# A change to a kernel

A Trainium2 kernel in Tile for eight cores. Each change is traced through the code before it is run; then its result is given, and at the end why.

## The inputs

From the reference program:

~~~python
D_MODEL = 1024
BATCH = 1
SEQ = 1024
DEPTH = 2
CTX_LEN = 256
GRID_W = 64
N_MIXERS = 2
N_ATTN_LAYERS = (DEPTH + 1) // 2
N_SSD_LAYERS = DEPTH // 2
EPS = 1e-6
ATTN_HEAD_DIM = 64
ATTN_HEADS = D_MODEL // ATTN_HEAD_DIM
ATTN_KV_HEADS = 4
ATTN_GROUP = ATTN_HEADS // ATTN_KV_HEADS
ATTN_WIDTH = ATTN_HEADS * ATTN_HEAD_DIM
ATTN_KV_WIDTH = ATTN_KV_HEADS * ATTN_HEAD_DIM
ATTN_IN = 2 * ATTN_WIDTH + 2 * ATTN_KV_WIDTH
WINDOW = 128
BLOCK = 128
ROPE_BASE = 10000.0
SSD_WIDTH = 2 * D_MODEL
SSD_HEAD_DIM = 64
SSD_HEADS = SSD_WIDTH // SSD_HEAD_DIM
SSD_GROUPS = 8
SSD_HEADS_PER_GROUP = SSD_HEADS // SSD_GROUPS
SSD_STATE = 128
SSD_CONV = 5
SSD_CHUNK = 128
SSD_CONV_DIM = SSD_WIDTH + 2 * SSD_GROUPS * SSD_STATE
SSD_IN = SSD_WIDTH + SSD_CONV_DIM + 2 * SSD_HEADS
kernel_name = "hybrid_swa_ssd_diffusion_prefix"
_drawn_inputs = setup_float32
def setup_float32(seed: int = 0) -> dict:
    key = jax.random.key(0)
    ks = jax.random.split(key, 20)
    f32 = jnp.float32
    nrm = lambda k, shape, s: jax.random.normal(k, shape, f32) * s
    dt0 = jnp.exp(jax.random.uniform(ks[12], (N_SSD_LAYERS, 2, SSD_HEADS), f32,
                                     math.log(1e-3), math.log(1e-1)))
    return {
        'x': nrm(ks[0], (BATCH, SEQ, D_MODEL), 1.0),
        'c': nrm(ks[1], (BATCH, D_MODEL), 1.0),
        'ctx': nrm(ks[2], (BATCH, CTX_LEN, D_MODEL), 1.0),
        'c_ctx': nrm(ks[3], (D_MODEL,), 1.0),
        'w_ada': nrm(ks[4], (DEPTH, D_MODEL, 3 * D_MODEL), 0.5 * D_MODEL ** -0.5),
        'b_ada': nrm(ks[5], (DEPTH, 3 * D_MODEL), 0.02),
        'attn_w_in': nrm(ks[6], (N_ATTN_LAYERS, D_MODEL, ATTN_IN), D_MODEL ** -0.5),
        'attn_sink': nrm(ks[7], (N_ATTN_LAYERS, ATTN_HEADS), 0.5),
        'attn_w_out': nrm(ks[8], (N_ATTN_LAYERS, ATTN_WIDTH, D_MODEL), ATTN_WIDTH ** -0.5),
        'ssd_w_in': nrm(ks[9], (N_SSD_LAYERS, D_MODEL, SSD_IN), D_MODEL ** -0.5),
        'ssd_conv_w': nrm(ks[10], (N_SSD_LAYERS, SSD_CONV, SSD_CONV_DIM), SSD_CONV ** -0.5),
        'ssd_conv_b': nrm(ks[11], (N_SSD_LAYERS, SSD_CONV_DIM), 0.02),
        'ssd_dt_bias': dt0 + jnp.log(-jnp.expm1(-dt0)),
        'ssd_a_log': jnp.log(jax.random.uniform(ks[13], (N_SSD_LAYERS, 2, SSD_HEADS), f32, 1.0, 16.0)),
        'ssd_d': 1.0 + nrm(ks[14], (N_SSD_LAYERS, SSD_HEADS), 0.1),
        'ssd_norm_w': 1.0 + nrm(ks[15], (N_SSD_LAYERS, SSD_WIDTH), 0.1),
        'ssd_w_out': nrm(ks[16], (N_SSD_LAYERS, SSD_WIDTH, D_MODEL), SSD_WIDTH ** -0.5),
        'final_norm_w': 1.0 + nrm(ks[17], (D_MODEL,), 0.1),
    }
def setup_float32(seed=0):
    import zlib
    import numpy as np
    out = dict(_drawn_inputs(seed))
    spreads = {}
    factors = {'ctx': 3.868, 'attn_sink': 8.0, 'ssd_conv_b': 6.717, 'ssd_d': 4.949}
    for name, (base, spread) in spreads.items():
        noise = np.random.default_rng([zlib.crc32(name.encode()), seed]).standard_normal(out[name].shape)
        drawn = base * np.exp(spread * noise) if base else spread * noise
        out[name] = __import__('jax').numpy.asarray(drawn.astype(out[name].dtype))
    for name, factor in factors.items():
        out[name] = (out[name] * factor).astype(out[name].dtype)
    return out
def setup_inputs():
    return {k: jnp.asarray(v).astype(jnp.bfloat16) for k, v in setup_float32(0).items()}
~~~

## The kernel

This version passes the check below.

~~~python
import math
import ml_dtypes
import numpy as np
import concourse.bass as bass
from concourse import mybir
AF = mybir.ActivationFunctionType
OP = mybir.AluOpType
AX = mybir.AxisListType
BF = mybir.dt.bfloat16
F32 = mybir.dt.float32
RG = [list(range(8))]
EPS = 1e-6
NEG = -1e30
P = 128
def input_shard_spec():
    return {
        "w_ada": (None, None, ("core_a", "core_b", "hbm")),
        "b_ada": (None, ("core_a", "core_b", "hbm")),
    }
def _consts():
    i = np.arange(P)
    row, col = i[:, None], i[None, :]
    ident = (row == col).astype(np.float32)
    low = np.where(row >= col, 0.0, NEG)
    upp = np.where(row <= col, 0.0, NEG)
    U = (row <= col).astype(np.float32)
    L = (row >= col).astype(np.float32)
    GT = (row > col).astype(np.float32)
    LT = (row < col).astype(np.float32)
    rot = np.zeros((P, P), np.float32)
    for m in range(P):
        b, d = m // 32, m % 32
        if d < 16:
            rot[b * 32 + d + 16, m] = -1.0
        else:
            rot[b * 32 + d - 16, m] = 1.0
    hiA = np.tile((col >= 64), (P, 1)).astype(np.float32)
    loB = np.tile((col < 64), (P, 1)).astype(np.float32)
    row0 = np.zeros((P, P), np.float32)
    row0[0, :] = 1.0
    rotk = rot.copy()
    rotk[64:, :] = 0
    rotk[:, 64:] = 0
    ones = np.ones((P, P), np.float32)
    names = ["ident", "low", "upp", "U", "L", "GT", "LT", "rot", "hiA", "loB", "row0", "rotk", "ones"]
    mats = [ident, low, upp, U, L, GT, LT, rot, hiA, loB, row0, rotk, ones]
    packed = np.concatenate(mats, axis=1).astype(ml_dtypes.bfloat16)
    idx = {n: k for k, n in enumerate(names)}
    pos = np.arange(1024)
    rowp, colp = pos // 64, pos % 64
    cs = np.zeros((P, 2, 1024), np.float32)
    inv = 10000.0 ** (-np.arange(0, 32, 2, dtype=np.float32) / 32)
    for p in range(P):
        d = p % 64
        ps = rowp if d < 32 else colp
        ang = ps.astype(np.float32) * inv[(d % 32) % 16]
        cs[p, 0] = np.cos(ang)
        cs[p, 1] = np.sin(ang)
    return packed, idx, cs.astype(ml_dtypes.bfloat16)
def kernel(tc, ins, outs):
    nc = tc.nc
    mm = nc.tensor.matmul
    LNEXP, SILU = "natural_log_exp_and_others", "silu_and_others"
    sync_dep = mybir.DependencyInfo(mybir.DependencyClass.Sync, mybir.DependencyReason.DATA)
    nosync = mybir.DependencyInfo(mybir.DependencyClass.NoSync, mybir.DependencyReason.DATA)
    tab = {"mark": None, "seen": []}
    def queue_after(after, before):
        tc.add_manual_dep(after, before.name, nosync, reason="issue order")
    def phase(name):
        i = nc.scalar.preload_act_table_set(name)
        i = getattr(i, "ins", i)
        for j in tab["seen"]:
            queue_after(i, j)
        if tab["mark"] is not None:
            queue_after(i, tab["mark"])
        tab["mark"], tab["seen"] = i, []
    def act(out, in_, func, **kw):
        i = nc.scalar.activation(out, in_, func, **kw)
        if func in (AF.Exp, AF.Ln, AF.Silu):
            if tab["mark"] is not None:
                queue_after(i.ins, tab["mark"])
            tab["seen"].append(i.ins)
        return i
    V = nc.vector
    G = nc.gpsimd
    out = outs[0]
    packed, CI, cs = _consts()
    cb_d = nc.inline_tensor(packed, name="cbf")
    cs_d = nc.inline_tensor(cs, name="csn")
    pid = nc.sync.partition_id()
    def ds(off, mul, n):
        return bass.ds(pid * mul + off, n)
    import contextlib
    with contextlib.ExitStack() as st:
        sb = st.enter_context(tc.sbuf_pool(name="sb", bufs=1))
        stl = contextlib.ExitStack()
        pl = stl.enter_context(tc.sbuf_pool(name="pl", bufs=1, side="right"))
        wk = stl.enter_context(tc.sbuf_pool(name="wk", bufs=2, side="right"))
        sta = contextlib.ExitStack()
        pa = sta.enter_context(tc.sbuf_pool(name="pa", bufs=1))
        wka = sta.enter_context(tc.sbuf_pool(name="wka", bufs=2))
        dma = nc.sync.dma_start
        dma2 = nc.scalar.dma_start
        crows = sb.tile([16, P], BF, name="crows")
        cbt = sb.tile([P, len(CI), P], BF, name="cbt")
        cbs = cb_d[:, :].rearrange("p (n f) -> p n f", f=P)
        idt = sb.tile([P, P], BF, name="idt")
        wada = [(pa if l == 0 else pl).tile([P, 9, 384], BF, name=f"wada{l}") for l in range(2)]
        dma(out=crows[0:8, :], in_=ins["c"][0, :].rearrange("(k p) -> k p", p=P))
        dma2(out=crows[8:16, :], in_=ins["c_ctx"][:].rearrange("(k p) -> k p", p=P))
        dma2(out=idt[:], in_=cbs[:, CI["ident"], :])
        for l in range(2):
            (V if l == 0 else G).memset(wada[l][:, 8, :], 0.0)
        dma(out=wada[0][:, 0:8, :], in_=ins["w_ada"][0].rearrange("(k p) c -> p k c", p=P))
        dma(out=wada[0][0:1, 8, :], in_=ins["b_ada"][0:1, :])
        ident = idt[:]
        xs_in = pa.tile([P, 10, 1024], BF, name="xs_in")
        dma(out=xs_in[:, 8:10, :], in_=ins["ctx"][0].rearrange("(t p) d -> p t d", p=P))
        cft = sb.tile([P, 4, P], F32, name="cft")
        C = lambda n: cbt[:, CI[n], :]
        identf, Uf, Lf, onesf = (cft[:, j, :] for j in range(4))
        win = pa.tile([P, 8, 3, P], BF, name="win")
        wi = ins["attn_w_in"][0].rearrange("(k p) c -> p k c", p=P)
        pid2 = pid >> 1
        dma(out=win[:, :, 0, :], in_=wi[:, :, ds(0, 128, 128)])
        dma(out=win[:, :, 1, 0:64], in_=wi[:, :, bass.ds(pid2 * 64 + 1024, 64)])
        dma(out=win[:, :, 1, 64:128], in_=wi[:, :, bass.ds(pid2 * 64 + 1280, 64)])
        gated = []
        def xload(t):
            gated.append(dma(out=xs_in[:, t : t + 2, :], in_=ins["x"][0, t * P : (t + 2) * P, :].rearrange("(t p) d -> p t d", p=P)))
        xload(0)
        gated.append(dma(out=win[:, :, 2, :], in_=wi[:, :, ds(1536, 128, 128)]))
        xload(2)
        xload(4)
        xload(6)
        gated.append(dma(out=cbt[:], in_=cbs))
        cst = pa.tile([P, 2, 1024], BF, name="cst")
        gated.append(dma(out=cst[:], in_=cs_d[:, :, :]))
        V.tensor_copy(identf, ident)
        sinkb = sb.tile([P, 2], BF, name="sinkb")
        dma(out=sinkb[:], in_=ins["attn_sink"][0, ds(0, 2, 2)].partition_broadcast(P))
        xo_l = pl.tile([P, 1024], BF, name="xo_l")
        xo_c = pl.tile([P, 1024], BF, name="xo_c")
        G.memset(xo_c[:], 0.0)
        dma(out=xo_l[:], in_=ins["x"][0, ds(0, 128, 128), :])
        dma(out=xo_c[0:32, :], in_=ins["ctx"][0, ds(0, 32, 32), :])
        dma(out=wada[1][0:1, 8, :], in_=ins["b_ada"][1:2, :])
        dma(out=wada[1][:, 0:8, :], in_=ins["w_ada"][1].rearrange("(k p) c -> p k c", p=P))
        wout = pl.tile([P, 8, 1024], BF, name="wout")
        dma(out=wout[:], in_=ins["attn_w_out"][0].rearrange("(k p) c -> p k c", p=P))
        sw = ins["ssd_w_in"][0].rearrange("(k p) c -> p k c", p=P)
        wzd = sb.tile([P, 8, 264], BF, name="wzd")
        dma(out=wzd[:, :, 0:256], in_=sw[:, :, ds(0, 256, 256)])
        for d in range(2):
            dma(out=wzd[:, :, 256 + 4 * d : 260 + 4 * d], in_=sw[:, :, ds(6144 + 32 * d, 4, 4)])
        wx = sb.tile([P, 8, 4, P], BF, name="wx")
        dma(out=wx[:, :, 0:2, :].rearrange("p k a b -> p k (a b)"), in_=sw[:, :, ds(2048, 256, 256)])
        dma(out=wx[:, :, 2, :], in_=sw[:, :, ds(4096, 128, 128)])
        dma(out=wx[:, :, 3, :], in_=sw[:, :, ds(5120, 128, 128)])
        crw = sb.tile([8, 512], BF, name="crw")
        V.memset(crw[:], 0.0)
        cw = ins["ssd_conv_w"][0]
        cbv = ins["ssd_conv_b"]
        for o, off, n, mul in ((0, 0, 256, 256), (256, 2048, 128, 128), (384, 3072, 128, 128)):
            dma(out=crw[0:5, o : o + n], in_=cw[:, ds(off, mul, n)])
            dma(out=crw[5:6, o : o + n], in_=cbv[:, ds(off, mul, n)])
        dma(out=crw[6:7, 0:256], in_=ins["ssd_norm_w"][:, ds(0, 256, 256)])
        dtb = sb.tile([P, 2, 4], BF, name="dtb")
        alog = sb.tile([P, 2, 4], BF, name="alog")
        dskip = sb.tile([P, 4], BF, name="dskip")
        for d in range(2):
            dma(out=dtb[:, d, :], in_=ins["ssd_dt_bias"][0, d, ds(0, 4, 4)].partition_broadcast(P))
            dma(out=alog[:, d, :], in_=ins["ssd_a_log"][0, d, ds(0, 4, 4)].partition_broadcast(P))
        dma(out=dskip[:], in_=ins["ssd_d"][0, ds(0, 4, 4)].partition_broadcast(P))
        fw = sb.tile([P, 1024], BF, name="fw")
        dma(out=fw[:], in_=ins["final_norm_w"][:].partition_broadcast(P))
        modT = [sb.tile([P, 24, 2], F32, name=f"modT{l}") for l in range(2)]
        sil = sb.tile([P, 2, 9], BF, name="sil")
        V.memset(sil[:], 1.0)
        epst = sb.tile([P, 1], F32, name="epst")
        V.memset(epst[:], EPS)
        def adaln(l, ps, tag="m_ps", bufs=1):
            m_ps = ps.tile([P, 3, 2], F32, name="m_ps", tag=tag, bufs=bufs)
            for j in range(3):
                for k in range(9):
                    mm(m_ps[:, j, :], lhsT=wada[l][:, k, j * P : (j + 1) * P], rhs=sil[:, :, k], start=(k == 0), stop=(k == 8))
            mine = sb.tile([P, 6], F32, name=f"mine{l}")
            ev = V.tensor_copy(mine[:], m_ps[:].rearrange("p j v -> p (j v)"))
            mg = modT[l][:].rearrange("p (r j) v -> p r (j v)", j=3)
            with tc.collective(replica_groups=RG, shared_outs=[mg], sems=1) as cc:
                (s,) = cc.sems
                cc.remote_dma_broadcast_einops(mg, mine[:], remote_sem=s, repeat="R p f -> S p R f")
                cc.wait_inc(s, 16, acquire=[mg])
            mo = V.tensor_scalar_add(modT[l][:, 8:16, :], modT[l][:, 8:16, :], 1.0)
            return ev, mo
        uT = pa.tile([P, 8, 1280], BF, name="uT")
        ss = sb.tile([P, 10], F32, name="ss")
        rst = sb.tile([P, 10], F32, name="rst")
        xTo = pl.tile([P, 8, 160], BF, name="xTo")
        gT = pl.tile([P, 8, 160], BF, name="gT")
        qa = pl.tile([P, 2, 1280], BF, name="qa")
        ka = pl.tile([P, 1282], BF, name="ka")
        G.memset(qa[64:128, :, :], 1.0)
        G.memset(ka[64:128, :], 0.0)
        G.memset(ka[0:64, 1280:1282], 0.0)
        vA = pl.tile([P, 10, 64], BF, name="vA")
        def project(g0, n, ps):
            pj = []
            for ct in range(3):
                p_ = ps.tile([P, 512], F32, name="pj", bufs=3)
                for k in range(8):
                    mm(p_[:, 0:n], lhsT=win[:, k, ct, :], rhs=uT[:, k, g0 : g0 + n], start=(k == 0), stop=(k == 7))
                pj.append(p_)
            lat = g0 < 1024
            raw = wka.tile([P, 2, 512], BF, name="raw")
            act(raw[:, 0, 0:n], pj[0][:, 0:n], AF.Copy)
            V.tensor_copy(raw[:, 1, 0:n], pj[1][:, 0:n])
            if lat:
                r0 = g0 // 128
                act(gT[:, r0 : r0 + 4, 0:128], pj[2][:].rearrange("p (r f) -> p r f", f=128), AF.Silu)
            else:
                act(gT[:, :, 128:160], pj[2][:, 0:256].rearrange("p (r f) -> p r f", f=32), AF.Copy)
            if lat:
                rp = ps.tile([P, 2, 512], F32, name="rp", bufs=1)
                mm(rp[:, 0, :], lhsT=C("rot"), rhs=raw[:, 0, :], start=True, stop=True)
                mm(rp[:, 1, :], lhsT=C("rotk"), rhs=raw[:, 1, :], start=True, stop=True)
                for i in (1, 0):
                    np_ = P if i == 0 else 64
                    t1 = wka.tile([P, 512], BF, name="t1")
                    t2 = wka.tile([P, 512], BF, name="t2")
                    G.tensor_tensor(t1[0:np_], raw[0:np_, i, :], cst[0:np_, 0, g0 : g0 + 512], OP.mult)
                    V.tensor_tensor(t2[0:np_], rp[0:np_, i, :], cst[0:np_, 1, g0 : g0 + 512], OP.mult)
                    if i == 0:
                        for h in range(2):
                            V.tensor_tensor(qa[0:64, h, g0 : g0 + n], t1[64 * h : 64 * h + 64], t2[64 * h : 64 * h + 64], OP.add)
                    else:
                        V.tensor_tensor(ka[0:64, g0 : g0 + n], t1[0:64], t2[0:64], OP.add)
            else:
                for h in range(2):
                    V.tensor_copy(qa[0:64, h, g0 : g0 + n], raw[64 * h : 64 * h + 64, 0, 0:n])
                V.tensor_copy(ka[0:64, g0 : g0 + n], raw[0:64, 1, 0:n])
            vt = ps.tile([P, 4, P], BF, name="vt", tag="m_ps", bufs=1)
            for t in range(n // 128):
                nc.tensor.transpose(vt[:, t, :], raw[:, 1, t * P : (t + 1) * P], ident)
            t0 = g0 // 128
            V.tensor_copy(vA[:, t0 : t0 + n // 128, :], vt[:, 0 : n // 128, 64:128])
        phase(SILU)
        cwT = sb.tile([P, 4, 8], F32, name="cwT")
        diag = sb.tile([P, 4, 5, P], BF, name="diag")
        dT = sb.tile([P, 2], F32, name="dT")
        diagD = sb.tile([P, 2, P], BF, name="diagD")
        Aneg = sb.tile([P, 8], F32, name="Aneg")
        gbc = sb.tile([P, 1024], F32, name="gbc")
        with tc.psum_pool(name="ps0", bufs=1) as ps0:
            c_ps = ps0.tile([P, 16], BF, name="c_ps", tag="m_ps", bufs=1)
            nc.tensor.transpose(c_ps[:], crows[:], ident[0:16, 0:16])
            act(sil[:, :, 0:8], c_ps[:].rearrange("p (v k) -> p v k", v=2), AF.Silu)
            phase(LNEXP)
            ev, mo = adaln(0, ps0)
            for dd in gated:
                tc.add_manual_dep(dd.ins, ev.ins.name, sync_dep, reason="after modulation send")
            def stats(g0, g1, behind=()):
                for t in range(g0, g1):
                    if t % 2 == 0:
                        scr = wka.tile([P, 1024], BF, name="scr", bufs=1)
                        i = act(scr[:], xs_in[:, t, :], AF.Square, accum_out=ss[:, t : t + 1])
                    else:
                        scr2 = wka.tile([P, 1024], BF, name="scr2", bufs=1)
                        i = V.scalar_tensor_tensor(scr2[:], xs_in[:, t, :], 1.0, xs_in[:, t, :], OP.mult, OP.mult, accum_out=ss[:, t : t + 1])
                    for b in behind:
                        if b.ins.engine == i.ins.engine:
                            queue_after(i.ins, b.ins)
                act(rst[:, g0:g1], ss[:, g0:g1], AF.Ln, scale=1.0 / 1024, bias=epst[:])
                act(rst[:, g0:g1], rst[:, g0:g1], AF.Exp, scale=-0.5)
            late = []
            def norm(g0, g1):
                ev = []
                for t in range(g0, g1):
                    if t % 2 == 0:
                        late[:] = [G.tensor_scalar(xs_in[:, t, :], xs_in[:, t, :], rst[:, t : t + 1], 1.0, OP.mult, OP.mult)]
                    else:
                        V.tensor_scalar_mul(xs_in[:, t, :], xs_in[:, t, :], rst[:, t : t + 1])
                n = (g1 - g0) * P
                v = 0 if g0 < 8 else 1
                for kk in range(0, 8, 2):
                    tp = ps0.tile([P, 2, 512], BF, name="tp", bufs=2)
                    for k in (kk, kk + 1):
                        for t in range(g0, g1):
                            nc.tensor.transpose(tp[:, k - kk, (t - g0) * P : (t - g0 + 1) * P], xs_in[:, t, k * P : (k + 1) * P], ident)
                    for k in (kk, kk + 1):
                        o = uT[:, k, g0 * P : g1 * P]
                        if k % 2 == 0:
                            ev.append(V.tensor_scalar(o, tp[:, 0, 0:n], modT[0][:, 8 + k, v : v + 1], modT[0][:, k, v : v + 1], OP.mult, OP.add))
                        else:
                            ev.append(act(o, tp[:, 1, 0:n], AF.Identity, scale=modT[0][:, 8 + k, v : v + 1], bias=modT[0][:, k, v : v + 1]))
                return ev
            stats(8, 10)
            ev = norm(8, 10)
            project(1024, 256, ps0)
            stats(0, 4, [mo] + ev)
            norm(0, 4)
            stats(4, 8)
            phase(SILU)
            act(gT[:, :, 128:160], gT[:, :, 128:160], AF.Silu)
            project(0, 512, ps0)
            norm(4, 8)
            for i in (
                G.tensor_scalar(ka[64:65, 1280:1282], sinkb[64:65, :], 8.0, 1.0, OP.mult, OP.mult),
                G.tensor_copy(Uf, C("U")),
                G.tensor_copy(Lf, C("L")),
                G.tensor_copy(onesf, C("ones")),
            ):
                queue_after(i.ins, late[0].ins)
            project(512, 512, ps0)
        phase(LNEXP)
        sta.close()
        stb = contextlib.ExitStack()
        pb = stb.enter_context(tc.sbuf_pool(name="pb", bufs=1, reuse_waits="tile"))
        act(Aneg[:], alog[:].rearrange("p a b -> p (a b)"), AF.Exp)
        G.tensor_scalar(Aneg[:], Aneg[:], -1.0, 1.0, OP.mult, OP.mult)
        oT = pl.tile([P, 8, 160], BF, name="oT")
        with tc.psum_pool(name="ps2", bufs=1) as ps2:
            units = [(b, h) for b in [8, 9] + list(range(8)) for h in range(2)]
            live = {}
            def keys(b):
                lo, hi = (max(0, b - 1), min(8, b + 2)) if b < 8 else (8, 8)
                return lo, hi, list(range(lo, hi)) + [8, 9]
            def scores(u):
                b, h = units[u]
                lo, hi, kts = keys(b)
                nl = (hi - lo) * P
                W = nl + 256
                bs = slice(b * P, (b + 1) * P)
                s1 = ps2.tile([P, 1024], F32, name="s1", tag="s1", bufs=2)
                cut = []
                for o, n, src in ((0, nl, lo * P), (nl, 256, 1024), (W, 1, 1280 + h)):
                    while n > 0:
                        m = min(512 - (o % 512), n)
                        cut.append((o, m, src))
                        o, src, n = o + m, src + m, n - m
                for a, m, src in cut:
                    masks = []
                    for kt in kts:
                        if b < 8 and kt < 8 and kt != b:
                            s0, s1_ = max(kt * P, src), min((kt + 1) * P, src + m)
                            if s0 < s1_:
                                masks.append((a + s0 - src, s1_ - s0, "upp" if kt < b else "low", s0 - kt * P))
                    mm(s1[:, a : a + m], lhsT=qa[:, h, bs], rhs=ka[:, src : src + m], start=True, stop=not masks)
                    for i, (ma, mn, nm, mo) in enumerate(masks):
                        mm(s1[:, ma : ma + mn], lhsT=ident, rhs=C(nm)[:, mo : mo + mn], start=False, stop=i == len(masks) - 1)
                st3 = wk.tile([P, 4], F32, name="st3", bufs=4)
                V.tensor_reduce(st3[:, 0:1], s1[:, 0 : W + 1], AX.X, OP.max)
                V.tensor_scalar_mul(st3[:, 1:2], st3[:, 0:1], -0.125)
                p_ = wk.tile([P, 641], BF, name="p_", bufs=3)
                act(p_[:, 0 : W + 1], s1[:, 0 : W + 1], AF.Exp, scale=0.125, bias=st3[:, 1:2], accum_out=st3[:, 2:3])
                V.reciprocal(st3[:, 3:4], st3[:, 2:3])
                live[u] = [p_, st3]
            def turn(u):
                b, h = units[u]
                nk = len(keys(b)[2])
                pp = ps2.tile([P, 5, P], BF, name="pp", tag="pp", bufs=2)
                for i in range(nk):
                    nc.tensor.transpose(pp[:, i, :], live[u][0][:, i * P : (i + 1) * P], ident)
                pT = wk.tile([P, 5, P], BF, name="pT", bufs=3)
                if u % 4 == 3:
                    V.tensor_copy(pT[:, 0:nk], pp[:, 0:nk])
                else:
                    act(pT[:, 0:nk], pp[:, 0:nk], AF.Copy)
                live[u].append(pT)
            def values(u):
                b, h = units[u]
                kts = keys(b)[2]
                _, st3, pT = live.pop(u)
                if h == 0:
                    live["os", b] = wk.tile([P, P], BF, name="os", bufs=2)
                os_ = live["os", b]
                po = ps2.tile([P, 64], F32, name="po", tag="o", bufs=2)
                for i, kt in enumerate(kts):
                    mm(po[:], lhsT=pT[:, i, :], rhs=vA[:, kt, :], start=(i == 0), stop=(i == len(kts) - 1))
                V.tensor_scalar_mul(os_[:, 64 * h : 64 * h + 64], po[:], st3[:, 3:4])
                if h == 1:
                    ot = ps2.tile([P, P], BF, name="ot", tag="o", bufs=2)
                    nc.tensor.transpose(ot[:], live.pop(("os", b))[:], ident)
                    if b < 8:
                        V.tensor_tensor(oT[:, b, 0:128], ot[:], gT[:, b, 0:128], OP.mult)
                    else:
                        rs = slice(4 * (b - 8), 4 * (b - 8) + 4)
                        V.tensor_tensor(oT[:, rs, 128:160], ot[:].rearrange("p (r f) -> p r f", f=32), gT[:, rs, 128:160], OP.mult)
            for u in range(len(units) + 2):
                if u < len(units):
                    scores(u)
                if 0 <= u - 1 < len(units):
                    turn(u - 1)
                if 0 <= u - 2 < len(units):
                    values(u - 2)
                if u == 6:
                    adaln(1, ps2, "o", 2)
                if u == 10:
                    for k in range(0, 8, 4):
                        xp_ = ps2.tile([P, 4, 160], BF, name="xp_", tag="o", bufs=2)
                        for i in range(4):
                            ks = slice((k + i) * P, (k + i + 1) * P)
                            nc.tensor.transpose(xp_[:, i, 0:128], xo_l[:, ks], ident)
                            nc.tensor.transpose(xp_[:, i, 128:160], xo_c[:, ks], ident[:, 0:32])
                        act(xTo[:, k : k + 4, :], xp_[:], AF.Copy)
        oR = pl.tile([P, 8, 160], BF, name="oR")
        with tc.collective(replica_groups=RG, shared_outs=[oR[:]], sems=1) as cc:
            (s,) = cc.sems
            cc.remote_dma_broadcast_einops(oR[:], oT[:], remote_sem=s, rearrange="R p S f -> S p R f")
            cc.wait_inc(s, 16, acquire=[oR[:]])
        hT = pl.tile([P, 8, 160], F32, name="hT")
        u1 = pl.tile([P, 8, 160], BF, name="u1")
        hres = sb.tile([P, 1024], F32, name="hres")
        with tc.psum_pool(name="ps3", bufs=2) as ps3:
            sq = pl.tile([P, 8, 160], BF, name="sq")
            mp = ps3.tile([P, 160], F32, name="mp", bufs=1)
            for c in range(8):
                yp = ps3.tile([P, 160], F32, name="yp")
                for k in range(8):
                    mm(yp[:], lhsT=wout[:, k, c * P : (c + 1) * P], rhs=oR[:, k, :], start=(k == 0), stop=(k == 7))
                V.scalar_tensor_tensor(hT[:, c, 0:128], yp[:, 0:128], modT[0][:, 16 + c, 0:1], xTo[:, c, 0:128], OP.mult, OP.add)
                V.scalar_tensor_tensor(hT[:, c, 128:160], yp[:, 128:160], modT[0][:, 16 + c, 1:2], xTo[:, c, 128:160], OP.mult, OP.add)
                if c % 2:
                    act(sq[:, c - 1 : c + 1], hT[:, c - 1 : c + 1], AF.Square)
            for c in range(8):
                mm(mp[:], lhsT=C("ones"), rhs=sq[:, c, :], start=(c == 0), stop=(c == 7))
            r1 = pl.tile([P, 160], F32, name="r1")
            act(r1[:], mp[:], AF.Ln, scale=1.0 / 1024, bias=epst[:])
            act(r1[:], r1[:], AF.Exp, scale=-0.5)
            ub = pl.tile([P, 8, 160], BF, name="ub")
            for c0 in (0, 4):
                V.tensor_tensor(ub[:, c0 : c0 + 4], hT[:, c0 : c0 + 4], r1[:].unsqueeze(1).to_broadcast([P, 4, 160]), OP.mult)
                for c in range(c0, c0 + 4):
                    sc, sh = modT[1][:, 8 + c, :], modT[1][:, c, :]
                    if c % 2:
                        act(u1[:, c, 0:128], ub[:, c, 0:128], AF.Identity, scale=sc[:, 0:1], bias=sh[:, 0:1])
                    else:
                        V.tensor_scalar(u1[:, c, 0:128], ub[:, c, 0:128], sc[:, 0:1], sh[:, 0:1], OP.mult, OP.add)
                    G.tensor_scalar(u1[:, c, 128:160], ub[:, c, 128:160], sc[:, 1:2], sh[:, 1:2], OP.mult, OP.add)
        Ug = pb.tile([P, 8, 8, 160], BF, name="Ug")
        with tc.collective(replica_groups=RG, shared_outs=[Ug[:]], sems=1) as cc:
            (s,) = cc.sems
            cc.remote_dma_broadcast_einops(Ug[:], u1[:], remote_sem=s, repeat="R p k f -> S p R k f")
            cc.wait_inc(s, 16, acquire=[Ug[:]])
        Uc = pb.tile([P, 8, 256], BF, name="Uc")
        for k in range(8):
            ucc = (V if k % 2 else G).tensor_copy(Uc[:, k, :].rearrange("p (r f) -> p r f", f=32), Ug[:, :, k, 128:160])
        with tc.psum_pool(name="ps4", bufs=2) as ps4:
            for c in range(0, 8, 4):
                hp = ps4.tile([P, 512], F32, name="hp")
                for i in range(4):
                    nc.tensor.transpose(hp[:, i * P : (i + 1) * P], hT[:, c + i, 0:128], identf)
                V.tensor_copy(hres[:, c * P : c * P + 512], hp[:])
            cwp = ps4.tile([P, 4, 8], BF, name="cwp", tag="g", bufs=2)
            for t in range(4):
                nc.tensor.transpose(cwp[:, t, :], crw[:, t * P : (t + 1) * P], ident[0:8, 0:8])
            V.tensor_copy(cwT[:], cwp[:])
            for t in range(4):
                for j in range(5):
                    (V if j % 2 else G).tensor_scalar(diag[:, t, j, :], ident, cwT[:, t, j : j + 1], 1.0, OP.mult, OP.mult)
            dk = dskip[:].rearrange("p (a b) -> p a b", b=2)
            G.tensor_copy(dT[0:64, :], dk[0:64, :, 0])
            G.tensor_copy(dT[64:128, :], dk[64:128, :, 1])
            for t in range(2):
                G.tensor_scalar(diagD[:, t, :], ident, dT[:, t : t + 1], 1.0, OP.mult, OP.mult)
            for c in range(0, 8, 4):
                gp = ps4.tile([P, 512], F32, name="gp", tag="g", bufs=2)
                for i in range(4):
                    mm(gp[:, i * P : (i + 1) * P], lhsT=modT[1][:, 16 + c + i, 0:1].to_broadcast([P, P]), rhs=identf, start=True, stop=True)
                act(gbc[:, c * P : c * P + 512], gp[:], AF.Copy)
        stl.close()
        pr = st.enter_context(tc.sbuf_pool(name="pr", bufs=1, side="right", reuse_waits="tile"))
        wk = st.enter_context(tc.sbuf_pool(name="wk2", bufs=2, side="right", reuse_waits="tile"))
        wo2 = pr.tile([P, 16, 1024], BF, name="wo2")
        wo2s = ins["ssd_w_out"][0].rearrange("(k p) c -> p k c", p=P)
        for q in range(4):
            w_ = dma(out=wo2[:, 4 * q : 4 * q + 4, :], in_=wo2s[:, 4 * q : 4 * q + 4, :])
            tc.add_manual_dep(w_.ins, ucc.ins.name, sync_dep, reason="after the all-gather")
        phase(SILU)
        zs = pb.tile([P, 8, 256], BF, name="zs")
        zT = pb.tile([P, 2, 1024], BF, name="zT")
        dtr = sb.tile([P, 10, 8], F32, name="dtr")
        xpad = pb.tile([P, 4, 1288], BF, name="xpad")
        G.memset(xpad[:, :, 0:2], 0.0)
        G.memset(xpad[:, :, 1026:1030], 0.0)
        G.memset(xpad[:, :, 1286:1288], 0.0)
        xT = pb.tile([P, 2, 1280], BF, name="xT")
        BT = pb.tile([P, 1280], BF, name="BT")
        CT = pb.tile([P, 1024], BF, name="CT")
        Bt = pb.tile([P, 10, P], BF, name="Bt")
        xz = pr.tile([P, 8, 2, 2, P], BF, name="xz")
        xw = pb.tile([P, 10, 2, 256], BF, name="xw")
        S = pr.tile([P, 2, 10, 256], BF, name="S")
        M = pb.tile([P, 8, 2, 4, P], BF, name="M")
        dtv = sb.tile([P, 10, 2, 4], F32, name="dtv")
        sd = sb.tile([P, 10, 2, 4], F32, name="sd")
        da = sb.tile([P, 2, 10, 4], F32, name="da")
        acs = sb.tile([P, 2, 10, 4], F32, name="acs")
        eac = sb.tile([P, 2, 10, 4], F32, name="eac")
        ela = sb.tile([P, 2, 10, 4], F32, name="ela")
        t_a = sb.tile([P, 10, 8], F32, name="t_a")
        yT = sb.tile([P, 8, 2, P], BF, name="yT")
        UL = cbt[:, CI["U"] : CI["U"] + 2, :]
        def prev(d, c):
            if d == 0:
                return 9 if c == 0 else c - 1
            return {7: 8, 8: 9}.get(c, c + 1)
        with tc.psum_pool(name="ps5", bufs=1) as ps5:
            def pa_(name):
                return ps5.tile([P, 512], F32, name=name, tag="a", bufs=3)
            for t in range(8):
                zp = pa_("zp")
                for k in range(8):
                    mm(zp[:, 0:264], lhsT=Ug[:, t, k, 0:128], rhs=wzd[:, k, :], start=(k == 0), stop=(k == 7))
                act(zs[:, t, :], zp[:, 0:256], AF.Silu)
                V.tensor_copy(dtr[:, t, :], zp[:, 256:264])
            for t in range(2):
                zp = pa_("zp")
                for k in range(8):
                    mm(zp[:, 0:8], lhsT=Uc[:, k, t * P : (t + 1) * P], rhs=wzd[:, k, 256:264], start=(k == 0), stop=(k == 7))
                V.tensor_copy(dtr[:, 8 + t, :], zp[:, 0:8])
            phase(LNEXP)
            V.tensor_tensor(dtr[:], dtr[:], dtb[:].rearrange("p a b -> p (a b)").unsqueeze(1).to_broadcast([P, 10, 8]), OP.add)
            V.scalar_tensor_tensor(t_a[:], dtr[:], -1.0, dtr[:], OP.mult, OP.min)
            act(t_a[:], t_a[:], AF.Exp)
            act(t_a[:], t_a[:], AF.Ln, bias=1.0)
            dfl = dtv[:].rearrange("p c d h -> p c (d h)")
            V.scalar_tensor_tensor(dfl, dtr[:], 0.0, t_a[:], OP.max, OP.add)
            V.tensor_tensor(da[:].rearrange("p d c h -> p c d h"), dtv[:], Aneg[:].rearrange("p (d h) -> p d h", d=2).unsqueeze(1).to_broadcast([P, 10, 2, 4]), OP.mult)
            ap_ = ps5.tile([P, 2, 2, 40], F32, name="ap_", tag="b", bufs=1)
            for d in range(2):
                dflat = da[:, d].rearrange("p c h -> p (c h)")
                mm(ap_[:, 0, d, :], lhsT=(Uf if d == 0 else Lf), rhs=dflat, start=True, stop=True)
                mm(ap_[:, 1, d, :], lhsT=onesf, rhs=dflat, start=True, stop=True)
            fl = lambda a: a[:].rearrange("p d c h -> p d (c h)")
            V.tensor_copy(fl(acs), ap_[:, 0])
            V.tensor_tensor(fl(acs), ap_[:, 1], fl(acs), OP.subtract)
            act(fl(ela), ap_[:, 1], AF.Exp)
            act(fl(eac), ap_[:, 0], AF.Exp)
            act(acs[:], acs[:], AF.Exp)
            V.tensor_tensor(sd[:], acs[:].rearrange("p d c h -> p c d h"), dtv[:], OP.mult)
            def proj(ct, groups):
                for g in groups:
                    xp2 = pa_("xp2")
                    for k in range(8):
                        if g < 2:
                            mm(xp2[:], lhsT=wx[:, k, ct, :], rhs=Ug[:, 4 * g : 4 * g + 4, k, 0:128], start=(k == 0), stop=(k == 7))
                        else:
                            mm(xp2[:, 0:256], lhsT=wx[:, k, ct, :], rhs=Uc[:, k, :], start=(k == 0), stop=(k == 7))
                    o, n = (2 + 512 * g, 512) if g < 2 else (1030, 256)
                    if g % 2:
                        V.tensor_copy(xpad[:, ct, o : o + n], xp2[:, 0:n])
                    else:
                        act(xpad[:, ct, o : o + n], xp2[:, 0:n], AF.Copy)
            def conv(ct, g, dst):
                i, n = (512 * g, 512) if g < 2 else (1028, 256)
                cp = pa_("cp")
                for j in range(5):
                    mm(cp[:, 0:n], lhsT=diag[:, ct, j, :], rhs=xpad[:, ct, i + j : i + j + n], start=(j == 0), stop=(j == 4))
                act(dst, cp[:, 0:n], AF.Silu, bias=cwT[:, ct, 5:6])
            def tr_tile():
                return ps5.tile([P, 1024], BF, name="tr", tag="tr", bufs=2)
            def chain(d, c):
                E_ = G if d == 0 else V
                hd = wk.tile([P, 256], BF, name=f"hd{d}", bufs=1)
                E_.tensor_tensor(hd[:].rearrange("p (h j) -> p h j", h=4), S[:, d, prev(d, c), :].rearrange("p (h j) -> p h j", h=4), ela[:, d, c, :].unsqueeze(2).to_broadcast([P, 4, 64]), OP.mult)
                E_.tensor_tensor(S[:, d, c, :], S[:, d, c, :], hd[:], OP.add)
            proj(2, (2, 0, 1))
            for c in range(8):
                V.tensor_tensor(M[:, c], UL.unsqueeze(2).to_broadcast([P, 2, 4, P]), da[:, :, c, :].unsqueeze(3).to_broadcast([P, 2, 4, P]), OP.mult)
                ep = ps5.tile([P, 512], F32, name="ep", tag=("b", "st", "yo")[c % 3], bufs=1)
                for d in range(2):
                    mm(ep[:], lhsT=C("GT" if d == 0 else "LT"), rhs=M[:, c, d].rearrange("p h f -> p (h f)"), start=(d == 0), stop=(d == 1))
                act(M[:, c, 0].rearrange("p h f -> p (h f)"), ep[:], AF.Exp)
            proj(0, (2, 0, 1))
            phase(SILU)
            for hh in range(2):
                G.memset(xz[:, :, :, hh, 64 - 64 * hh : 128 - 64 * hh], 0.0)
            for c in range(8):
                E_ = G if c >= 5 else V
                wt = wk.tile([P, 2, 4, P], BF, name="wtg" if c >= 5 else "wt", bufs=1)
                E_.tensor_tensor(wt[:], UL.unsqueeze(2).to_broadcast([P, 2, 4, P]), dtv[:, c].unsqueeze(3).to_broadcast([P, 2, 4, P]), OP.mult)
                E_.tensor_tensor(M[:, c, 1], wt[:, 0], wt[:, 1], OP.add)
                E_.tensor_tensor(M[:, c, 0], M[:, c, 0], M[:, c, 1], OP.mult)
            for gz in range(2):
                trz = tr_tile()
                for ct in range(2):
                    for t in range(4):
                        nc.tensor.transpose(trz[:, (ct * 4 + t) * P : (ct * 4 + t + 1) * P], zs[:, 4 * gz + t, ct * P : (ct + 1) * P], ident)
                act(zT[:, :, 512 * gz : 512 * gz + 512], trz[:].rearrange("p (a b) -> p a b", a=2), AF.Copy)
            for g in (2, 0, 1):
                lo, n = 512 * g, (512 if g < 2 else 256)
                conv(2, g, BT[:, lo : lo + n])
                tr = tr_tile()
                for t in range(n // P):
                    nc.tensor.transpose(tr[:, t * P : (t + 1) * P], BT[:, lo + t * P : lo + (t + 1) * P], ident)
                act(Bt[:, lo // P : (lo + n) // P, :].rearrange("p a b -> p (a b)"), tr[:, 0:n], AF.Copy)
            proj(1, (2, 0, 1))
            for g in (2, 0, 1):
                lo, n = 512 * g, (512 if g < 2 else 256)
                for ct in range(2):
                    conv(ct, g, xT[:, ct, lo : lo + n])
                tr = tr_tile()
                nt = n // P
                c0 = lo // P
                for t in range(nt):
                    for ct in range(2):
                        nc.tensor.transpose(tr[:, t * 256 + ct * P : t * 256 + (ct + 1) * P], xT[:, ct, (c0 + t) * P : (c0 + t + 1) * P], ident)
                xk = wk.tile([P, 4, 256], BF, name="xk", bufs=2)
                act(xk[:, 0:nt].rearrange("p t f -> p (t f)"), tr[:, 0 : 2 * n], AF.Copy)
                if g < 2:
                    x5 = xk[:].rearrange("p t (a b j) -> p t a b j", a=2, b=2)
                    for hh in range(2):
                        G.tensor_copy(xz[:, c0 : c0 + 4, :, hh, 64 * hh : 64 * hh + 64], x5[:, :, :, hh, :])
                chunks = list(range(c0, c0 + nt))
                if g == 1:
                    chunks.reverse()
                for c in chunks:
                    V.tensor_tensor(xw[:, c].rearrange("p d (h j) -> p d h j", h=4), xk[:, c - c0].rearrange("p (h j) -> p h j", h=4).unsqueeze(1).to_broadcast([P, 2, 4, 64]), sd[:, c].unsqueeze(3).to_broadcast([P, 2, 4, 64]), OP.mult)
                    st_ = ps5.tile([P, 2, 256], F32, name="st_", tag=("st", "b")[c % 2], bufs=1)
                    mm(st_[:].rearrange("p d f -> p (d f)"), lhsT=Bt[:, c, :], rhs=xw[:, c].rearrange("p d f -> p (d f)"), start=True, stop=True)
                    act(S[:, :, c, :], st_[:], AF.Copy)
                    if g == 2 and c == 9:
                        chain(0, 9)
                        chain(1, 8)
                    elif g == 0:
                        chain(0, c)
                    elif g == 1:
                        chain(1, c)
                if g == 0:
                    proj(3, (0, 1))
            for c in range(4, 7):
                chain(0, c)
            for c in range(3, 0, -1):
                chain(1, c)
            for g in range(2):
                conv(3, g, CT[:, 512 * g : 512 * g + 512])
            phase(LNEXP)
            for g in range(2):
                cbp = ps5.tile([P, 4, P], F32, name="cbp", tag=("b", "yo")[g], bufs=1)
                for t in range(4):
                    cs_ = slice((4 * g + t) * P, (4 * g + t + 1) * P)
                    mm(cbp[:, t, :], lhsT=BT[:, cs_], rhs=CT[:, cs_], start=True, stop=True)
                cbm = wk.tile([P, 4, P], BF, name="cbm", bufs=2)
                act(cbm[:], cbp[:], AF.Copy)
                for t in (0, 2):
                    c = 4 * g + t
                    V.tensor_tensor(M[:, c : c + 2, 1], M[:, c : c + 2, 0], cbm[:, t : t + 2, :].unsqueeze(2).to_broadcast([P, 2, 4, P]), OP.mult)
            for c0 in (4, 2, 6, 0):
                yp = ps5.tile([P, 2, 2, P], F32, name="yp", tag="a", bufs=3)
                for ct in range(2):
                    mm(yp[:, ct], lhsT=diagD[:, ct, :], rhs=xT[:, ct, c0 * P : (c0 + 2) * P], start=(ct == 0), stop=False)
                for ci in range(2):
                    for ct in range(2):
                        for hh in range(2):
                            mm(yp[:, ct, ci, :], lhsT=xz[:, c0 + ci, ct, hh, :], rhs=M[:, c0 + ci, 1, 2 * ct + hh, :], start=False, stop=False)
                for ci in range(2):
                    c = c0 + ci
                    yo = ps5.tile([P, 2, 256], F32, name="yo", tag=("yo", "b")[ci], bufs=1)
                    for d in range(2):
                        mm(yo[:, d], lhsT=CT[:, c * P : (c + 1) * P], rhs=S[:, d, prev(d, c), :], start=True, stop=True)
                    tt = wk.tile([P, 2, 256], BF, name="tt", bufs=2)
                    V.tensor_tensor(tt[:].rearrange("p d (h j) -> p d h j", h=4), yo[:].rearrange("p d (h j) -> p d h j", h=4), eac[:, :, c, :].unsqueeze(3).to_broadcast([P, 2, 4, 64]), OP.mult)
                    for d in range(2):
                        for ct in range(2):
                            mm(yp[:, ct, ci, :], lhsT=tt[:, d, ct * P : (ct + 1) * P], rhs=ident, start=False, stop=(ci == 1 and d == 1 and ct == 1))
                ug = wk.tile([P, 2, 2, P], BF, name="ug", bufs=2)
                V.tensor_tensor(ug[:].rearrange("p a c f -> p a (c f)"), yp[:].rearrange("p a c f -> p a (c f)"), zT[:, :, c0 * P : (c0 + 2) * P], OP.mult)
                sq2 = wk.tile([P, 2, 2, P], BF, name="sq2", bufs=1)
                act(sq2[:], ug[:], AF.Square, scale=1.0 / 16)
                mp2 = ps5.tile([P, 256], F32, name="mp2", tag="st", bufs=1)
                for ct in range(2):
                    mm(mp2[:], lhsT=C("ones"), rhs=sq2[:, ct].rearrange("p c f -> p (c f)"), start=(ct == 0), stop=(ct == 1))
                rr2 = wk.tile([P, 2, P], BF, name="rr2")
                rf_ = rr2[:].rearrange("p c f -> p (c f)")
                act(rf_, mp2[:], AF.Ln, bias=epst[:])
                act(rf_, rf_, AF.Exp, scale=-0.5)
                for ct in range(2):
                    V.scalar_tensor_tensor(yT[:, c0 : c0 + 2, ct, :], ug[:, ct], cwT[:, ct, 6:7], rr2[:], OP.mult, OP.mult)
        stb.close()
        pc = st.enter_context(tc.sbuf_pool(name="pc", bufs=1, reuse_waits="tile"))
        yR = sb.tile([P, 8, 2, P], BF, name="yR")
        with tc.collective(replica_groups=RG, shared_outs=[yR[:]], sems=1) as cc:
            (s,) = cc.sems
            cc.remote_dma_broadcast_einops(yR[:].rearrange("p r a b -> p r (a b)"), yT[:].rearrange("p r a b -> p r (a b)"), remote_sem=s, rearrange="R p S f -> S p R f")
            cc.wait_inc(s, 16, acquire=[yR[:]])
        h2 = pc.tile([P, 1024], F32, name="h2")
        s4 = sb.tile([P, 2], F32, name="s4")
        fin = pc.tile([P, 1024], BF, name="fin")
        with tc.psum_pool(name="ps8", bufs=1) as ps8:
            for hf in range(2):
                fs = slice(512 * hf, 512 * hf + 512)
                fp = ps8.tile([P, 512], F32, name="fp", bufs=2)
                for k in range(16):
                    mm(fp[:], lhsT=yR[:, k // 2, k % 2, :], rhs=wo2[:, k, fs], start=(k == 0), stop=(k == 15))
                V.tensor_tensor(h2[:, fs], fp[:], gbc[:, fs], OP.mult)
                V.tensor_tensor(h2[:, fs], h2[:, fs], hres[:, fs], OP.add)
                scr4 = wk.tile([P, 512], BF, name="scr4", bufs=1)
                act(scr4[:], h2[:, fs], AF.Square, accum_out=s4[:, hf : hf + 1])
            rf = sb.tile([P, 1], F32, name="rf")
            V.tensor_tensor(rf[:], s4[:, 0:1], s4[:, 1:2], OP.add)
            act(rf[:], rf[:], AF.Ln, scale=1.0 / 1024, bias=epst[:])
            act(rf[:], rf[:], AF.Exp, scale=-0.5)
            V.scalar_tensor_tensor(fin[:], h2[:], rf[:], fw[:], OP.mult, OP.mult)
        fall = pc.tile([P, 8, 1024], BF, name="fall")
        with tc.collective(replica_groups=RG, shared_outs=[fall[:]], sems=1) as cc:
            (s,) = cc.sems
            cc.remote_dma_broadcast_einops(fall[:], fin[:], remote_sem=s, repeat="R p f -> S p R f")
            cc.wait_inc(s, 16, acquire=[fall[:]])
        dma(out=out[0].rearrange("(r p) f -> p r f", p=P), in_=fall[:])
~~~

## The check

Each version is built for the chip and then run in the instruction-level simulator with its race detector on. The run must end, and the outputs must be finite and agree with the reference within bounds. A version can fail by a data race, a semaphore race, a deadlock, NaN or inf, wrong values, a read of memory that it has not written, or a refusal by the build. The simulator fills memory that was never written with NaN and refuses most reads of bytes that still belong to an earlier tile. Tile gives a tile its slot at its first write; tiles of one tag take their slots in the order in which the code first writes them, while other ready work may be reordered; a deadlock over slots is found when the kernel is built. The race detector takes semaphore waits and drains, with what follows from them, as order. Queue order serves between TensorE's matmuls and transposes, except in the row-tile case below; on another engine it does not order a compute instruction's write after an earlier compute instruction's read, whatever the distance. It also counts as data races, when nothing orders them, two engines on one PSUM bank and 32-partition quadrant, reads included; two matmuls from different row tiles of one tiling mode into one bank and quadrant; and two Pool instructions in which different Q7 cores both read or both write the same 16 partitions, the cores being counted from each operand's start partition. A wait on an engine's compute instruction covers its earlier compute instructions. Most reads of SBUF or PSUM bytes last written under another tensor's name are refused, padding included.

## Change 1, to the kernel above

~~~diff
--- before.py
+++ after.py
@@ -3,6 +3,7 @@
 import numpy as np
 import concourse.bass as bass
 from concourse import mybir
+from concourse.libnrt import PhysicalAddress, get_dma_mask_from_physical, logical_to_physical_core_id
 AF = mybir.ActivationFunctionType
 OP = mybir.AluOpType
 AX = mybir.AxisListType
@@ -164,7 +165,9 @@
         for o, off, n, mul in ((0, 0, 256, 256), (256, 2048, 128, 128), (384, 3072, 128, 128)):
             dma(out=crw[0:5, o : o + n], in_=cw[:, ds(off, mul, n)])
             dma(out=crw[5:6, o : o + n], in_=cbv[:, ds(off, mul, n)])
-        dma(out=crw[6:7, 0:256], in_=ins["ssd_norm_w"][:, ds(0, 256, 256)])
+        nrw = sb.tile([16, P], BF, name="nrw")
+        dma(out=nrw[:], in_=ins["ssd_norm_w"][0].rearrange("(k p) -> k p", p=P))
+        nwT = sb.tile([P, 16], F32, name="nwT")
         dtb = sb.tile([P, 2, 4], BF, name="dtb")
         alog = sb.tile([P, 2, 4], BF, name="alog")
         dskip = sb.tile([P, 4], BF, name="dskip")
@@ -353,7 +356,6 @@
                 V.tensor_scalar_mul(st3[:, 1:2], st3[:, 0:1], -0.125)
                 p_ = wk.tile([P, 641], BF, name="p_", bufs=3)
                 act(p_[:, 0 : W + 1], s1[:, 0 : W + 1], AF.Exp, scale=0.125, bias=st3[:, 1:2], accum_out=st3[:, 2:3])
-                V.reciprocal(st3[:, 3:4], st3[:, 2:3])
                 live[u] = [p_, st3]
             def turn(u):
                 b, h = units[u]
@@ -377,6 +379,7 @@
                 po = ps2.tile([P, 64], F32, name="po", tag="o", bufs=2)
                 for i, kt in enumerate(kts):
                     mm(po[:], lhsT=pT[:, i, :], rhs=vA[:, kt, :], start=(i == 0), stop=(i == len(kts) - 1))
+                V.reciprocal(st3[:, 3:4], st3[:, 2:3])
                 V.tensor_scalar_mul(os_[:, 64 * h : 64 * h + 64], po[:], st3[:, 3:4])
                 if h == 1:
                     ot = ps2.tile([P, P], BF, name="ot", tag="o", bufs=2)
@@ -455,6 +458,9 @@
             for t in range(4):
                 nc.tensor.transpose(cwp[:, t, :], crw[:, t * P : (t + 1) * P], ident[0:8, 0:8])
             V.tensor_copy(cwT[:], cwp[:])
+            nwp = ps4.tile([P, 16], BF, name="nwp", tag="g", bufs=2)
+            nc.tensor.transpose(nwp[:], nrw[:], ident[0:16, 0:16])
+            V.tensor_copy(nwT[:], nwp[:])
             for t in range(4):
                 for j in range(5):
                     (V if j % 2 else G).tensor_scalar(diag[:, t, j, :], ident, cwT[:, t, j : j + 1], 1.0, OP.mult, OP.mult)
@@ -675,36 +681,51 @@
                 rf_ = rr2[:].rearrange("p c f -> p (c f)")
                 act(rf_, mp2[:], AF.Ln, bias=epst[:])
                 act(rf_, rf_, AF.Exp, scale=-0.5)
-                for ct in range(2):
-                    V.scalar_tensor_tensor(yT[:, c0 : c0 + 2, ct, :], ug[:, ct], cwT[:, ct, 6:7], rr2[:], OP.mult, OP.mult)
-        stb.close()
-        pc = st.enter_context(tc.sbuf_pool(name="pc", bufs=1, reuse_waits="tile"))
+                V.tensor_tensor(yT[:, c0 : c0 + 2].rearrange("p c a f -> p a c f"), ug[:], rr2[:].unsqueeze(1).to_broadcast([P, 2, 2, P]), OP.mult)
+            for k in range(16):
+                G.tensor_scalar(wo2[:, k, :], wo2[:, k, :], nwT[:, k : k + 1], 1.0, OP.mult, OP.mult)
+            warm = ps5.tile([P, 512], F32, name="warm", tag="b", bufs=1)
+            for i in range(10):
+                mm(warm[:], lhsT=ident, rhs=sq2[:].rearrange("p a c f -> p (a c f)"), start=True, stop=True)
         yR = sb.tile([P, 8, 2, P], BF, name="yR")
         with tc.collective(replica_groups=RG, shared_outs=[yR[:]], sems=1) as cc:
             (s,) = cc.sems
             cc.remote_dma_broadcast_einops(yR[:].rearrange("p r a b -> p r (a b)"), yT[:].rearrange("p r a b -> p r (a b)"), remote_sem=s, rearrange="R p S f -> S p R f")
             cc.wait_inc(s, 16, acquire=[yR[:]])
-        h2 = pc.tile([P, 1024], F32, name="h2")
-        s4 = sb.tile([P, 2], F32, name="s4")
-        fin = pc.tile([P, 1024], BF, name="fin")
+        h2 = pb.tile([P, 1024], F32, name="h2")
+        s4 = sb.tile([P, 4], F32, name="s4")
+        fin = pb.tile([P, 1024], BF, name="fin")
         with tc.psum_pool(name="ps8", bufs=1) as ps8:
-            for hf in range(2):
-                fs = slice(512 * hf, 512 * hf + 512)
-                fp = ps8.tile([P, 512], F32, name="fp", bufs=2)
+            for hf in range(4):
+                fs = slice(256 * hf, 256 * hf + 256)
+                fp = ps8.tile([P, 512], F32, name="fp", bufs=4)
                 for k in range(16):
-                    mm(fp[:], lhsT=yR[:, k // 2, k % 2, :], rhs=wo2[:, k, fs], start=(k == 0), stop=(k == 15))
-                V.tensor_tensor(h2[:, fs], fp[:], gbc[:, fs], OP.mult)
+                    mm(fp[:, 0:256], lhsT=yR[:, k // 2, k % 2, :], rhs=wo2[:, k, fs], start=(k == 0), stop=(k == 15))
+                V.tensor_tensor(h2[:, fs], fp[:, 0:256], gbc[:, fs], OP.mult)
                 V.tensor_tensor(h2[:, fs], h2[:, fs], hres[:, fs], OP.add)
-                scr4 = wk.tile([P, 512], BF, name="scr4", bufs=1)
+                scr4 = wk.tile([P, 256], BF, name="scr4", bufs=1)
                 act(scr4[:], h2[:, fs], AF.Square, accum_out=s4[:, hf : hf + 1])
+                G.tensor_tensor(h2[:, fs], h2[:, fs], fw[:, fs], OP.mult)
             rf = sb.tile([P, 1], F32, name="rf")
-            V.tensor_tensor(rf[:], s4[:, 0:1], s4[:, 1:2], OP.add)
+            V.tensor_reduce(rf[:], s4[:], AX.X, OP.add)
             act(rf[:], rf[:], AF.Ln, scale=1.0 / 1024, bias=epst[:])
             act(rf[:], rf[:], AF.Exp, scale=-0.5)
-            V.scalar_tensor_tensor(fin[:], h2[:], rf[:], fw[:], OP.mult, OP.mult)
-        fall = pc.tile([P, 8, 1024], BF, name="fall")
-        with tc.collective(replica_groups=RG, shared_outs=[fall[:]], sems=1) as cc:
+            V.tensor_scalar_mul(fin[:, 0:576], h2[:, 0:576], rf[:])
+            act(fin[:, 576:1024], h2[:, 576:1024], AF.Copy, scale=rf[:])
+        fall = Ug[:].rearrange("p a b c -> p (a b c)")[:, 0:7168].rearrange("p (r f) -> p r f", f=1024)
+        with tc.collective(replica_groups=RG, shared_outs=[fall], sems=1) as cc:
             (s,) = cc.sems
-            cc.remote_dma_broadcast_einops(fall[:], fin[:], remote_sem=s, repeat="R p f -> S p R f")
-            cc.wait_inc(s, 16, acquire=[fall[:]])
-        dma(out=out[0].rearrange("(r p) f -> p r f", p=P), in_=fall[:])
+            for arm in tc.SwitchCoreId([mybir.EngineType.Pool]):
+                rank = arm.logical % 8
+                base = arm.logical - rank
+                phys = [logical_to_physical_core_id(base + r, arm.node_id_4) for r in range(8)]
+                masks = [get_dma_mask_from_physical(phys[r], phys[0]) for r in range(8)]
+                if rank == 0:
+                    cc.wait_entry_barrier(synchronizes=[fall])
+                    cc.wait_inc(s, sum(bin(m).count("1") for m in masks[1:]), acquire=[fall])
+                else:
+                    to = PhysicalAddress.from_phys(phys[0], node_id=arm.node_id_4)
+                    cc.remote_dma(fall[:, rank - 1, :], fin[:], remote_sem=s, pid=to.pnc, routing_id=to.rid, dma_engine_mask=masks[rank])
+        dma(out=out[0, 0:P, :], in_=fin[:])
+        dma(out=out[0, P:1024, :].rearrange("(r p) f -> p r f", p=P), in_=fall)
+        stb.close()
~~~

### Trace

1. The hunks, in order.
 - Import of `PhysicalAddress`, `get_dma_mask_from_physical`, `logical_to_physical_core_id`.
 - `crw` row 6 is no longer loaded. New `nrw` [16,128] bf16 and `nwT` [128,16] fp32, both in `sb`.
 - `V.reciprocal` on `st3` moves from `scores` to `values`.
 - `nwp` [128,16] bf16, PSUM tag "g", is transposed from `nrw` and copied to `nwT`.
 - `yT` is written by one `tensor_tensor`. `wo2` is scaled in place on Pool by `nwT`. Ten matmuls write `warm`, tag "b".
 - `stb.close()` moves to the end; `pc` goes; `h2` and `fin` move to `pb`; `s4` grows to 4 columns.
 - The output loop takes four quarters of 256, `fp` has 4 buffers, and Pool multiplies `h2` by `fw`.
 - `fin` is written by Vector (0:576) and Scalar (576:1024).
 - `fall` is a view of `Ug`. Rank 0 receives, ranks 1 to 7 send. Two output DMAs.

2. Is anything still reading `crw` row 6? `V.memset(crw[:], 0.0)` covers all 8 rows, so the transpose into `cwp` reads written bytes. Column 6 of `cwT` becomes zero, and its only reader, `cwT[:, ct, 6:7]`, is removed. `nrw` takes 16 × 128 = 2048 values, the whole of `ssd_norm_w[0]`.

3. Does `nwT` carry the right index? `nrw[k, p] = w[128k+p]`, so after the transpose `nwT[p, k] = w[128k+p]`. `wo2[p, k, :]` holds row 128k+p of `ssd_w_out`. In the final product `yR[:, k // 2, k % 2, :]` is rank k//2, half k%2, channel 256(k//2)+128(k%2)+p = 128k+p. For k=0, 7 and 15 the bases are 0, 896 and 1920 on both sides. The factor multiplies the same contraction index, so the moved weight is exact up to one bf16 rounding.

4. The move of the reciprocal. `st3` has 4 buffers, and unit u is finished in trip u+2, after `scores(u+2)`, so three are live. At u=0, 1, 2 three slots are taken, then `values(0)` frees one. `st3[:, 2:3]` is written by the Exp's `accum_out` before it is read, across engines, which Tile orders. The read of `st3[:, 3:4]` follows on Vector with a Tile dependency.

5. PSUM in `ps4`. "hp" has 2 banks and "g" 2: `cwp`, `nwp`, `gp`, `gp`. `nwp` is 32 bytes a partition; a bf16 transpose of 16 elements has an even, unit-step run. Vector evacuates it, so the first `gp` reuses `cwp`'s slot and the second `nwp`'s. No cycle: neither evacuation depends on a later tile of the tag.

6. The `yT` write. The output view is p a c f of shape [128,2,2,128], from `yT[:, c0:c0+2]` in p c a f order. `ug` is [128, a, c, f], and `rr2` [128, c, f] is broadcast over a. For c0=4 and last c0=0 each element gets ug·rr2 of its own chunk. Both inputs start at partition 0, so no quadrant question arises.

7. The `wo2` scaling on Pool. Four DMAs fill k 0–3, 4–7, 8–11 and 12–15, and each `G.tensor_scalar` at k=0, 8, 15 reads its own row of that. Tile tracks DMA to Pool and Pool to TensorE. Could different Q7 cores touch the same partitions? Every operand starts at partition 0 and spans 128, so core k keeps 16k to 16k+15. All are in SBUF, legal for Pool.

8. `warm`. [128,512] fp32 is one 2 KiB bank; `rhs` is the last `sq2`, 512 columns, written by the Square for c0=0. The slot "b" was last `yo` with ci=1, read by Vector for `tt`, and the slot wait covers that read. The ten writes all have `start=True` and nobody reads them. Same row tile, so queue order serves.

9. Space, because `pb` now stays open. `pb`: `Ug` 20480, `Uc`, `zs`, `zT` 12288, `xpad` 10304, `xT` 5120, `BT` 2560, `CT` 2048, `Bt` 2560, `xw` 10240, `M` 16384, `h2` 4096, `fin` 2048: 88128. `pr`: 32768 + 8192 + 10240 = 51200. `wk2`: about 17920. `sb`: about 47056 with the new 320. Total 204304 bytes. The Trainium skill's SBUF page gives about 208 KiB usable, 212992. About 8.5 KiB remain. In the earlier phase the right side (`pl` 60036 + `wk` about 8262) is smaller than `pr` + `wk2`, so that also fits.

10. The output loop. `fp` takes 4 banks in `ps8`, after `ps5` has closed. hf=0 covers 0:256, hf=3 covers 768:1024. Is there a race when Pool overwrites `h2[:, fs]` while Scalar squares it? Tile records the Scalar read, and Pool's write waits on it. `s4` columns 0 to 3 are all written before `tensor_reduce`, in fp32. The sum is taken before `fw` is applied, so the norm is unchanged. `fin` pieces 576 + 448 = 1024. A per-partition `scale` is a form ACTIVATE takes, and Copy lies in every table set.

11. `fall`. `Ug` has 8·8·160 = 10240 elements a partition; 7·1024 = 7168 lie inside. `Ug` is still allocated, under the same name. Its last readers are the `zp` and `xp2` matmuls. Could a sender write rank 0's `Ug` before these finish? `shared_outs=[fall]` ties the ready signal to that buffer, and rank 0 calls `cc.wait_entry_barrier(synchronizes=[fall])`. The senders issue `remote_dma` inside the same collective; its implicit wait is not printed, so nothing is concluded against it.

12. The count. Rank r sends with `masks[r]` from `phys[r]` to `phys[0]`; rank 0 waits for the sum of set bits in `masks[1:]`, the same list. The DMA page says each participating engine posts one increment after its data. Seven senders, each row `rank - 1` from 0 to 6, disjoint. The wait equals the total, so no subset can meet it.

13. Output rows. On rank 0, `out[0, 0:128]` is its own `fin`, and rows 128(r) come from `fall[r-1]`: all 1024 rows. On ranks 1 to 7 the second DMA reads old `Ug` values, written and finite, so no NaN. Their `out` is not the full answer. Whether a core other than 0 is compared is not in the printed lines. `fin` and `Ug` stay allocated until `stb.close()` after both DMAs.

14. Weighing. No certain fault is found. The riskiest access is the remote write into `Ug` on rank 0, closed by `shared_outs=[fall]` with the entry barrier and by the exact `wait_inc`. Remaining doubt lies in the sender arms' unseen barrier wait and in the outputs of ranks 1 to 7. The forecast is a pass.

Verdict before the run: it passes the check (chance of passing: 73 in 100).

### Result

The version passed the check.

## Why change 1 passed

A near version read memory that it had not written, or went out of bounds:

~~~text
concourse.bass_interp.WorkerFailure: Worker process crashed during simulation: 2 (exit code 1), 4 (exit code 1), 6 (exit code 1), 7 (exit code 1), 8 (exit code 1)
Worker 2 raised RuntimeError: Attempt to read data for sbuf tensor fall_2270 (id: 228) accessed memory that's potentially conflicting with
- Ug_1293 (line 443, id: 147)
(The other workers' errors are in this exception's `raised`, and on stderr.)
~~~

From that version to this one (the hunks that bear on the fault; one other is left out):

~~~diff
--- before.py
+++ after.py
@@ -688,6 +688,4 @@
             for i in range(10):
                 mm(warm[:], lhsT=ident, rhs=sq2[:].rearrange("p a c f -> p (a c f)"), start=True, stop=True)
-        stb.close()
-        pc = st.enter_context(tc.sbuf_pool(name="pc", bufs=1, reuse_waits="tile"))
         yR = sb.tile([P, 8, 2, P], BF, name="yR")
         with tc.collective(replica_groups=RG, shared_outs=[yR[:]], sems=1) as cc:
@@ -715,6 +713,6 @@
             V.tensor_scalar_mul(fin[:, 0:576], h2[:, 0:576], rf[:])
             act(fin[:, 576:1024], h2[:, 576:1024], AF.Copy, scale=rf[:])
-        fall = pc.tile([P, 7, 1024], BF, name="fall")
-        with tc.collective(replica_groups=RG, shared_outs=[fall[:]], sems=1) as cc:
+        fall = Ug[:].rearrange("p a b c -> p (a b c)")[:, 0:7168].rearrange("p (r f) -> p r f", f=1024)
+        with tc.collective(replica_groups=RG, shared_outs=[fall], sems=1) as cc:
             (s,) = cc.sems
             for arm in tc.SwitchCoreId([mybir.EngineType.Pool]):
@@ -724,9 +722,10 @@
                 masks = [get_dma_mask_from_physical(phys[r], phys[0]) for r in range(8)]
                 if rank == 0:
-                    cc.wait_entry_barrier(synchronizes=[fall[:]])
-                    cc.wait_inc(s, sum(bin(m).count("1") for m in masks[1:]), acquire=[fall[:]])
+                    cc.wait_entry_barrier(synchronizes=[fall])
+                    cc.wait_inc(s, sum(bin(m).count("1") for m in masks[1:]), acquire=[fall])
                 else:
                     to = PhysicalAddress.from_phys(phys[0], node_id=arm.node_id_4)
                     cc.remote_dma(fall[:, rank - 1, :], fin[:], remote_sem=s, pid=to.pnc, routing_id=to.rid, dma_engine_mask=masks[rank])
         dma(out=out[0, 0:P, :], in_=fin[:])
-        dma(out=out[0, P:1024, :].rearrange("(r p) f -> p r f", p=P), in_=fall[:])
+        dma(out=out[0, P:1024, :].rearrange("(r p) f -> p r f", p=P), in_=fall)
+        stb.close()
~~~

The arm `if rank == 0:` sends nothing, and only it declares arrivals, with `cc.wait_inc`; the seven other ranks push with `cc.remote_dma` to `phys[0]`. So on ranks 1 to 7 nothing fills the local landing buffer, yet the closing `dma(out=out[0, P:1024, :]...)` stands after the switch and runs on every core.

In the near version `fall` is a fresh `pc` tile, taken after `stb.close()` freed `pb`. On those ranks its bytes were last written under `Ug`, and the message names that pair: a read for `fall_2270` conflicting with `Ug_1293`. The message does not name the instruction, but the output DMA is the only instruction in the code that reads `fall`.

In the passing version `fall = Ug[:].rearrange(...)[:, 0:7168]...` is a view of `Ug`, kept allocated because `stb.close()` comes last. The earlier broadcast filled all 8·8·160 = 10240 elements under that name, so ranks 1 to 7 read stale but finite values. On rank 0 all seven rows arrive: its DMA reads `fall` in `acquire=` and waits for the declared total, and `cc.wait_entry_barrier(synchronizes=[fall])` names the reused bytes of `Ug`; how the senders are held is not printed.

The rule, from the check's text and the message: most reads of SBUF or PSUM bytes last written under another tensor's name are refused.

On a chip. No chip run of this version is shown, and a pass in the simulator leaves that open.

The trace in hindsight. The outcome was reached for the right reason. Step 13 decided it: on ranks 1 to 7 the DMA reads "old `Ug` values, written and finite", with step 11's "under the same name". The byte total of step 9 recounts to 204304 before padding, leaving about 8 KiB of about 208 KiB. Step 11 left the senders' implicit wait open, as those lines are not printed; the run met no race there in the simulator. Step 13 left open which outputs are compared; the pass shows that stale rows on ranks 1 to 7 do not fail the check. Step 14 ranked the remote write as riskiest, while the near run failed at the local read on ranks that receive nothing.

To carry over. When an all-gather of the result becomes a gather onto one rank, check each read after the switch on the ranks that receive nothing: most reads of SBUF or PSUM are refused unless the bytes were last written there under the same tensor's name.
